# A change to a kernel

A Trainium2 kernel in raw Bass. Each change is traced through the code before it is run; then its result is given, and at the end why.

## The inputs

From the reference program:

~~~python
D_MODEL = 1024
BATCH = 1
SEQ = 512
DEPTH = 2
CHUNK = 64
MEM_LEN = 256
SGU_BLOCK = 128
A_GROUPS = 4
A_WIDTH = D_MODEL // 2
A_GROUP_DIM = A_WIDTH // A_GROUPS
POOL_WINDOWS = (2, 4, 8, 16)
B_WIDTH = D_MODEL // 2
B_GROUP_DIM = B_WIDTH // len(POOL_WINDOWS)
C_WIDTH = D_MODEL
CONV_K = 3
XATTN_HEADS = 4
XATTN_HEAD_DIM = D_MODEL // XATTN_HEADS
D_FF = ((8 * D_MODEL // 3 + 127) // 128) * 128
FFN_CONV_K = 3
LN_EPS = 1e-5
DEEPNORM_ALPHA = (2 * DEPTH) ** 0.25
DEEPNORM_BETA = (8 * DEPTH) ** -0.25
N_EVEN = (DEPTH + 1) // 2
N_ODD = DEPTH // 2
DEPTH_2 = 1
HEAD_DIM = 64
D_RWKV = 512
D_ATT = 512
D_MIX = D_RWKV + D_ATT
N_RWKV_HEADS = D_RWKV // HEAD_DIM
N_ATT_HEADS = D_ATT // HEAD_DIM
LORA_W = 64
LORA_A = 64
N_LEFT_CHUNKS = 8
BAND = (N_LEFT_CHUNKS + 1) * CHUNK
REL_CLIP = 128
N_REL = CHUNK + REL_CLIP
RMS_EPS = 1e-6
GN_EPS = 64e-5
D_SHIFT = 4 * D_RWKV + LORA_W + LORA_A
D_IN = D_SHIFT + 4 * D_ATT
_drawn_inputs = setup_inputs
def setup_inputs(seed=0):
    out = dict(first_inputs(seed))
    for name, value in second_inputs(seed + 1).items():
        if name != "x":
            out[name + "_2"] = value
    return out
def setup_inputs(seed=0):
    import zlib
    import numpy as np
    out = dict(_drawn_inputs(seed))
    spreads = {}
    factors = {'sgu_ln_g': 7.416,
     'sgu_ln_b': 8.0,
     'sgu_b': 2.964,
     'ffn_conv_b': 8.0,
     'b_ada_2': 4.616,
     'w2_2': 5.457,
     'k_k_2': 39.01,
     'k_a_2': 6.187,
     'lnx_g_2': 4.535,
     'lnx_b_2': 26.996,
     'q_norm_g_2': 8.0,
     'k_norm_g_2': 8.0,
     'rel_bias_2': 6.832}
    for name, (base, spread) in spreads.items():
        noise = np.random.default_rng([zlib.crc32(name.encode()), seed]).standard_normal(out[name].shape)
        drawn = base * np.exp(spread * noise) if base else spread * noise
        out[name] = jnp.asarray(drawn.astype(out[name].dtype))
    for name, factor in factors.items():
        out[name] = (out[name] * factor).astype(out[name].dtype)
    return out
~~~

## The kernel

This version passes the check below. Parts that the changes do not touch are left out, as marked.

~~~python
from contextlib import ExitStack
import concourse.bass as bass
from concourse import mybir
F = mybir.dt.float32
FR = mybir.dt.float32r
ALU = mybir.AluOpType
ACT = mybir.ActivationFunctionType
AX = mybir.AxisListType
P = 128
D = 1024
T = 512
DFF = 2816
ALPHA = 4.0 ** 0.25
NR = 4
NH = 5
# ... lines 16 to 27 left out
class Sig:
    def __init__(self, sem, step, engine, latest, counted):
        self.sem, self.step, self.engine, self.latest = sem, step, engine, latest
        self.counted, self.values, self.n = counted, {}, 0
    def up(self, *names):
        self.n += self.step
        for name in names:
            self.values[name] = self.n
        self.latest[self.engine] = (self.sem, self.n)
        return self.sem, self.step
    def at(self, name):
        return self.sem, 1 if self.counted is None else self.counted[name]
class Banks:
# ... lines 41 to 43 left out
    def take(self, name):
        i = self.idle.pop(0)
        self.former[name], self.holder[i], self.place[name] = self.holder.get(i), name, i
        return self.tiles[i]
    def back(self, *names):
        self.idle += [self.place[name] for name in names]
    def tile(self, name):
        return self.tiles[self.place[name]]
    def vacant(self, name):
        old = self.former[name]
        if old is None or self.counted is None:
            return []
        return [self.counted[old]]
    def empties(self, name, sig, *events):
        got = sig.up(*events)
        self.values[name] = (sig.sem, sig.n)
        return got
def build(nc, I, out):
    with ExitStack() as ctx:
# ... lines 63 to 72 left out
        SCR = sb("SCR", [P, 3136])
        CST = sb("CST", [P, 144])
        VEC = sb("VEC", [P, 384])
        SM = sb("SM", [P, 256])
# ... lines 77 to 82 left out
        VH, VL = [[sb(f"{name}{i}", [P, 2, 512]) for i in range(NH)] for name in ("VH", "VL")]
        LAST = sb("LAST", [P, 4096])
        PS = [ctx.enter_context(nc.psum_tensor(f"ps{i}", [P, 512], F)) for i in range(8)]
# ... lines 86 to 92 stand in the diff
        def semaphore(name):
            if name not in sems:
                sems[name] = ctx.enter_context(nc.semaphore(name))
            return sems[name]
        blank, counted = Blank(), None
        for engines in (None, nc):
            latest, sigs = {}, {}
            def sig(name, engine, step=1):
                if name not in sigs:
                    sigs[name] = Sig(semaphore(name), step, engine, latest, counted and counted[0][name])
# ... lines 103 to 109 stand in the diff
                counted = ({k: s.values for k, s in sigs.items()}, ps.values)
            else:
                block = ctx.enter_context(nc.Block())
                block.tensor(runs[0])
                block.vector(runs[1])
                block.scalar(runs[2])
# ... lines 116 to 122 stand in the diff
    stats = SM[:, 64:112].rearrange("p (t j s) -> p t j s", t=4, j=2)
    mv = SM[:, 112:120].rearrange("p (t s) -> p t s", s=2)
    vr, rs = SM[:, 120:124], SM[:, 124:128]
    def big(off, n, a=None):
        v = BIG[:, off:off + n]
        return v if a is None else v.rearrange("p (a b) -> p a b", a=a)
    def late(off, n, a=None):
        v = LATE[:, off:off + n] if off < 4096 else LAST[:, off - 4096:off - 4096 + n]
        return v if a is None else v.rearrange("p (a b) -> p a b", a=a)
    def k4(x):
        return x.rearrange("p (k n) -> p k n", k=4)
    vcol = {}
    for name, n in VEC_COLS:
        vcol[name] = sum(k for _, k in VEC_COLS[:len(vcol)])
# ... lines 137 to 211 left out
    n_in2, n_out2 = first["in2", "k"], first["out2", 0]
    raw_of = [i % NR for i in range(n_in2)] + [i % 3 for i in range(n_chunks - n_in2)]
    half_of = [(i + 1) % NH for i in range(n_in2)] + [i % 3 for i in range(n_out2 - n_in2)] + [0, 1, 2, 0, 1, 3, 4, 2]
    def before(places, i):
        return max((j for j in range(i) if places[j] == places[i]), default=None)
# ... lines 217 to 222 left out
    w_in = [sig(f"w_in{i}", "dma", 16) for i in range(NR)]
    w_hi, w_lo = sig("w_hi", "A"), sig("w_lo", "V")
    gemm, turn = sig("gemm", "PE"), sig("turn", "PE")
    x_hi, x_lo = sig("x_hi", "A"), sig("x_lo", "V")
    cst_in, vec_in = sig("cst_in", "dma", 16), sig("vec_in", "dma", 16)
    mem_in = [sig(f"mem_in{q}", "dma", 16) for q in range(2)]
    x_in = [sig(f"x_in{i}", "dma", 16) for i in range(5)]
# ... lines 230 to 237 stand in the diff
    mix_pe, mix_a, mix_v, mix_g = sig("mix_pe", "PE"), sig("mix_a", "A"), sig("mix_v", "V"), sig("mix_g", "G")
    xa_pe, xa_a, xa_v = sig("xa_pe", "PE"), sig("xa_a", "A"), sig("xa_v", "V")
    ffn_a, ffn_v = sig("ffn_a", "A"), sig("ffn_v", "V")
    ada_pe, ada_v, ada_g = sig("ada_pe", "PE"), sig("ada_v", "V"), sig("ada_g", "G")
    c_a = sig("c_act", "A")
    sum_in = {name: [sig(f"sum_{name}{g}", "dma", 16) for g in range(2)] for name in ("t1", "t2", "t3", "t4")}
    tok_out, tok_in = sig("tok_out", "dma", 16), [sig(f"tok_in{i}", "dma", 16) for i in range(3)]
    dn_a = sig("dn_a", "A")
    made = {"hi": 0, "lo": 0, "w": 0}
    def hi_to(e, n):
        while made["hi"] < min(n, n_chunks):
# ... lines 249 to 251 left out
            if before(half_of, i) is not None:
                e.wait_ge(*gemm.at(("used", before(half_of, i))))
            if half_of[i] > 2 and i >= n_out2:
                e.wait_ge(*x_lo.at(("y2", 7)))
            e.activation(halves_of(i)[0][:, :, 0:w], raw(i)[:, :, 0:w], ACT.Copy).then_inc(*w_hi.up(i))
# ... lines 257 to 266 left out
    def load_to(e, n):
        while made["w"] < min(n, n_chunks):
            i = made["w"]
            if before(raw_of, i) is not None:
                e.wait_ge(*w_lo.at(before(raw_of, i)))
# ... lines 272 to 288 left out
    def gemm_t(e, stage, nm, ntok=T, side=None, ready=None, order=(0, 1, 2, 3)):
        i0 = first[stage]
        bs = [ps.take((stage, m)) for m in range(nm)]
        for c in range(4):
            i = i0 + c
            wh, wl = halves_of(i)
            e.wait_ge(*w_lo.at(i))
            if ready and c == 0:
                for kt in range(2):
                    e.wait_ge(*ready(x_hi, kt))
                    for m in range(nm):
                        ms = slice(128 * m, 128 * m + 128)
                        if kt == 0:
                            for w in ps.vacant((stage, m)):
                                e.wait_ge(*w)
                        e.matmul(bs[m][:, 0:ntok], wh[:, kt, ms], XH[:, kt, 0:ntok], start=kt == 0, stop=False)
                        e.matmul(bs[m][:, 0:ntok], wl[:, kt, ms], XH[:, kt, 0:ntok], start=False, stop=False)
                    e.wait_ge(*ready(x_lo, kt))
                    for m in range(nm):
                        r = e.matmul(bs[m][:, 0:ntok], wh[:, kt, 128 * m:128 * m + 128], XL[:, kt, 0:ntok], start=False,
                                     stop=False)
                r.then_inc(*gemm.up(("used", i)))
                continue
            for m in range(nm):
                if c == 0:
                    for w in ps.vacant((stage, m)):
                        e.wait_ge(*w)
                for k in range(2):
                    kt = 2 * c + k
                    if ready and m == 0:
                        e.wait_ge(*ready(x_lo, kt))
                    ms = slice(128 * m, 128 * m + 128)
                    r = mm3(e, bs[m][:, 0:ntok], wh[:, k, ms], wl[:, k, ms], XH[:, kt, 0:ntok], XL[:, kt, 0:ntok],
                            kt == 0, kt == 7)
                    if kt == 7:
                        r.then_inc(*gemm.up((stage, m), *[("used", i)] * (m == nm - 1)))
                    elif m == nm - 1 and k == 1:
                        r.then_inc(*gemm.up(("used", i)))
                if side and m == 1:
                    side()
            if side:
                side()
        ps.back(*[(stage, m) for m in order[:nm]])
    def gemm_c(e, stage, nm, side=None, per=2, each=iter(())):
# ... lines 333 to 390 left out
            e.activation(VT[:, t, 256 * n:256 * n + 256], ps.tile(("kvv", l, n, t))[:, 0:256], ACT.Copy).then_inc(
                *ps.empties(("kvv", l, n, t), kv_out, ("v", l, n, t)))
    def gemm_late(e, stage, nm, turned, order=(0, 1, 2, 3), fill=None):
# ... lines 394 to 423 left out
    def gemm_n(e, stage, xs, nc4, nt=4, final=None, ready=None, side=None):
# ... lines 425 to 427 left out
        def part(c, t):
# ... lines 429 to 441 left out
            if c == nc4 - 1:
                r.then_inc(*gemm.up((stage, t), *[("used", i)] * (t == nt - 1)))
            elif t == nt - 1:
                r.then_inc(*gemm.up(("used", i)))
# ... lines 446 to 469 left out
    def turn_act(e, n, t, hi=XH, halves=(0, 1)):
        for q in halves:
            e.wait_ge(*turn.at((n, t, q)))
            e.activation(hi[:, 4 * q:4 * q + 4, 128 * t:128 * t + 128], k4(ps.tile((n, t, q))[:, :]),
                         ACT.Copy).then_inc(*x_hi.up((n, t, q)))
    def turn_dve(e, n, t, hi=XH, lo=XL, halves=(0, 1)):
        for q in halves:
            e.wait_ge(*x_hi.at((n, t, q)))
            e.tensor_tensor(lo[:, 4 * q:4 * q + 4, 128 * t:128 * t + 128], k4(ps.tile((n, t, q))[:, :]),
                            hi[:, 4 * q:4 * q + 4, 128 * t:128 * t + 128].bitcast(F),
# ... lines 480 to 486 stand in the diff
    vt = big(2048, 2048, 4)
    ca = SM[:, 188:196]
    cc = VEC[:, vcol["c"]:vcol["c"] + 8]
# ... lines 490 to 493 left out
    def x_hi_act(e, i):
        e.wait_ge(*x_in[i].at("x"))
        e.activation(XH[:, x_part(i), :], xt[:, x_part(i), :], ACT.Copy).then_inc(*x_hi.up(("x", i)))
# ... lines 497 to 500 left out
    def v0_hi_act(e, k):
        e.wait_ge(*v0_in[k].at("w"))
        e.activation(WH[half_of[0]][:, k, :], RAW[0][:, k, :], ACT.Copy).then_inc(*w_hi.up(("v0", k), *[0] * k))
# ... lines 504 to 509 left out
    def v_pe(e):
# ... lines 511 to 528 left out
        r.then_inc(*gemm.up(("used", i0)))
        for c in range(1, 4):
# ... lines 531 to 533 left out
            for t in range(4):
# ... lines 535 to 537 left out
                if c == 3:
                    r.then_inc(*gemm.up((n, t), *[("used", i0 + c)] * (t == 3)))
                elif t == 3:
                    r.then_inc(*gemm.up(("used", i0 + c)))
# ... lines 542 to 549 left out
    def start_act(e):
# ... lines 551 to 558 left out
        for q in range(2):
            e.wait_ge(*mem_in[q].at("mem"))
            e.activation(MH[:, mem_part(q), :], memt[:, mem_part(q), :], ACT.Copy).then_inc(*x_hi.up(("mem", q)))
# ... lines 562 to 566 left out
        for n in range(7):
            hi_to(e, first["kvk", 0, n] + NH)
# ... lines 569 to 577 stand in the diff
        for k in range(2):
            x_lo_dve(e, k)
# ... lines 580 to 585 left out
        for q in range(2):
            e.wait_ge(*x_hi.at(("mem", q)))
            e.tensor_tensor(ML[:, mem_part(q), :], memt[:, mem_part(q), :], MH[:, mem_part(q), :].bitcast(F),
# ... lines 589 to 598 left out
        e.wait_ge(*vec_in.at("vec"))
        e.wait_ge(*c_a.at("tanh"))
# ... lines 601 to 609 stand in the diff
    def start_pool(e):
        e.wait_ge(*mem_in[1].at("mem"))
        e.dma_start(lg, I["sgu_ln_g"][0].partition_broadcast(P)).then_inc(*mixw_in.up())
        e.dma_start(lb, I["sgu_ln_b"][0].partition_broadcast(P)).then_inc(*mixw_in.up())
        e.dma_start(wmT, I["sgu_w_t"]).then_inc(*mixw_in.up())
        e.dma_start(sgb, I["sgu_b"][0].partition_broadcast(P)).then_inc(*mixw_in.up())
        e.dma_start(pw, I["pool_w"][0].rearrange("g c d -> c g d")).then_inc(*mixw_in.up("mixw"))
        e.dma_start(VEC[:, :], I["vec"]).then_inc(*vec_in.up("vec"))
    def start_sync(e):
        xs_in, w = I["x_t"].rearrange("p (k n) -> p k n", n=T), I["ab_w_in"][4]
# ... lines 620 to 626 left out
        for q in range(2):
            load_to(e, NR + q)
            e.dma_start(memt[:, mem_part(q), :], I["mem_t"].rearrange("p (k n) -> p k n", n=256)[:, mem_part(q), :]).then_inc(
                *mem_in[q].up("mem"))
        load_to(e, NR + 4)
        e.dma_start(CST[:, :], I["cst"]).then_inc(*cst_in.up("cst"))
        load_to(e, first["ab", "u"] + 4)
        for t in range(4):
            e.dma_start(XR[:, t, :], I["x"][0][128 * t:128 * t + 128, :]).then_inc(*xr_in.up("x"))
# ... lines 636 to 662 left out
    def out_ln_pe(e, n, ready):
        def behind(t):
            e.wait_ge(*cst_in.at("cst"))
# ... lines 666 to 928 left out
    def cross_act(e, l, turned):
# ... lines 930 to 940 left out
        def keys(h):
# ... lines 942 to 946 left out
            e.activation(Kh[h], KT[:, 2 * h:2 * h + 2, :], ACT.Copy).then_inc(*xa_a.up(("kh", l, h)))
        def memory(h):
            c = slice(256 * h, 256 * h + 256)
            e.wait_ge(*kv_out.at(("v", l, h, 1)))
            e.activation(Vh[:, :, c], VT[:, :, c], ACT.Copy).then_inc(*xa_a.up(("vh", l, h, 0), ("vh", l, h, 1)))
        def memory_new(n):
            hi_to(e, first["kvv", l, n] + 2)
            for t in range(2):
                e.wait_ge(*gemm.at(("kvv", l, n, t)))
                e.activation(Vh[:, t, 256 * n:256 * n + 256], ps.tile(("kvv", l, n, t))[:, 0:256], ACT.Copy).then_inc(
# ... lines 957 to 960 left out
        for b in range(2):
            hi_to(e, first["q", l, b] + 4 + NH)
            for m in range(4):
                e.wait_ge(*gemm.at((("q", l, b), m)))
                e.activation(Qh[4 * b + m], ps.tile((("q", l, b), m))[:, :], ACT.Copy).then_inc(*xa_a.up(("qh", l, 4 * b + m)))
# ... lines 966 to 983 left out
        def turns(h):
            for mt in range(2):
# ... lines 986 to 988 left out
                e.activation(PTh[h % 2][:, mt, :], ps.tile(("pt", l, h, mt))[:, :], ACT.Copy).then_inc(
                    *xa_a.up(("pt", l, h, mt)))
        def values(h):
            for d in range(2):
                e.wait_ge(*xa_pe.at(("pv", l, h, d)))
                e.activation(XH[:, 2 * h + d, :], ps.tile(("pv", l, h, d))[:, :], ACT.Copy).then_inc(
# ... lines 995 to 1003 left out
        for h in range(1, 4):
            if h < 3:
# ... lines 1006 to 1013 stand in the diff
        def keys(h):
            e.wait_ge(*xa_a.at(("kh", l, h)))
            e.tensor_tensor(Kl[h], KT[:, 2 * h:2 * h + 2, :], Kh[h].bitcast(F), ALU.subtract).then_inc(*xa_v.up(("kl", l, h)))
        def memory(h):
            c = slice(256 * h, 256 * h + 256)
            e.wait_ge(*xa_a.at(("vh", l, h, 1)))
            e.tensor_tensor(Vl[:, :, c], VT[:, :, c], Vh[:, :, c].bitcast(F), ALU.subtract).then_inc(
                *xa_v.up(("vl", l, h, 0), ("vl", l, h, 1)))
        def memory_new(n):
            c = slice(256 * n, 256 * n + 256)
            for t in range(2):
                e.wait_ge(*xa_a.at(("vh", l, n, t)))
                e.tensor_tensor(Vl[:, t, c], ps.tile(("kvv", l, n, t))[:, 0:256], Vh[:, t, c].bitcast(F),
                                ALU.subtract).then_inc(*ps.empties(("kvv", l, n, t), xa_v, ("vl", l, n, t)))
# ... lines 1028 to 1074 left out
        scores(3)
        for h in range(1, 4):
            if h < 3:
# ... lines 1078 to 1085 stand in the diff
        return n * len(ADA) // 80
    def side_slots(engine):
        count = [0]
        def side():
            for step in range(ada_due(count[0]), ada_due(count[0] + 1)):
# ... lines 1091 to 1163 stand in the diff
            hi_to(e, first["kvk", 1, 1] + 1)
        turn_act(e, turned, 2)
        turn_act(e, turned, 3)
        if l == 0:
            keys_act(e, 1, 1)
        for nb in range(10):
# ... lines 1170 to 1183 left out
    def gate_act(e, l, nb, i):
# ... lines 1185 to 1189 left out
        e.activation(gp[i][:, 2:514], ps.tile(key)[:, :], ACT.Copy).then_inc(*ps.empties(key, ffn_a, ("g", l, j)))
    def gelu_act(e, l, nb, i):
        j = 2 * nb + i
        e.wait_ge(*ffn_v.at(("c", l, j)))
        e.activation(gc[i], gc[i], ACT.Gelu_apprx_tanh, bias=vec(f"fcb{l}", j)).then_inc(*ffn_a.up(("gelu", l, j)))
    def up_dve(e, l, turned):
        side = side_slots(ada_step_dve(e))
# ... lines 1197 to 1203 left out
        for nb in range(11):
# ... lines 1205 to 1242 left out
        e.tensor_tensor(hT[:, j, :], gc[i], ps.tile((("up", l, nb), i))[:, :], ALU.mult).then_inc(
            *ps.empties((("up", l, nb), i), ffn_v, ("h", l, j)))
# ... lines 1245 to 1252 left out
    def token_sums(e, l, k):
# ... lines 1254 to 1260 left out
        else:
            e.wait_ge(*gemm.at(("kvv", 1, 3, 1)))
# ... lines 1263 to 1265 left out
        e.tensor_tensor(a21, a21, a22, ALU.subtract).then_inc(*ffn_v.up(("s1", l, k)))
# ... lines 1267 to 1270 left out
    def token_out(e, l, k):
        pair_of, last = token_place(l)
        e.wait_ge(*ffn_v.at(("s", l, k)))
        e.dma_start(d_tok[l][k][:, 0:512], pair_of).then_inc(*tok_out.up())
        e.dma_start(d_tok[l][k][:, 512:768], last).then_inc(*tok_out.up((l, k)))
    def token_in(e, l, i):
        name, k = LOADED[i]
# ... lines 1278 to 1284 stand in the diff
        if name == "B":
            e.wait_ge(*tok_out.at((l, k)))
            e.dma_start(ring[i % 3], d_tok[l][k][:, 0:512]).then_inc(*tok_in[i % 3].up((l, i)))
        else:
            e.wait_ge(*tok_out.at((l, 10)))
            e.dma_start(ring[i % 3][:, 0:256 * pair(k)].rearrange("p (k n) -> p k n", n=256),
                        d_tok[l][2 * k:2 * k + pair(k), :, 512:768].rearrange("k p n -> p k n")).then_inc(
# ... lines 1292 to 1294 left out
    RINGED = [n for kind in ("AB", "D", "E") for n in range(2, 40) if ITEMS[n][0] in kind]
# ... lines 1296 to 1324 left out
    def item_hi(e, l, n):
        name, k = ITEMS[n]
        if n < 2:
            e.wait_ge(*(gemm.at(("kvv", 1, 3, 1)) if l else xa_pe.at(("pv", 0, 3, 1))))
# ... lines 1329 to 1333 left out
        else:
            e.wait_ge(*gemm.at(("used", first["ffn", l] + item_last(RINGED[RINGED.index(n) - 8]))))
        if name == "A":
            e.wait_ge(*ffn_v.at(("s1", l, k)))
        elif name in "BD":
# ... lines 1339 to 1342 left out
        e.activation(item_view(n, item_home(l, n)[0]), item_from(n), ACT.Copy).then_inc(*x_hi.up(("item", l, n)))
# ... lines 1344 to 1458 left out
    def down_act(e, l):
# ... lines 1460 to 1466 left out
        for s in range(34):
            if s == 20:
                for u in range(2):
                    e.wait_ge(*gemm.at(("down", l, 1, u)))
                    e.activation(U[u], ps.tile(("down", l, 1, u))[:, :], ACT.Copy).then_inc(
# ... lines 1472 to 1479 left out
        hi_to(e, n_in2)
        square_act(e, 0)
        xn_act(e, 0)
# ... lines 1483 to 1490 stand in the diff
        n, i0 = ("ffn", l), first["ffn", l]
        limit = n_in2 if l else n_chunks
        def x(t, j):
# ... lines 1494 to 1564 left out
                item_lo(e, l, m)
        row_end(0)
# ... lines 1567 to 1582 stand in the diff
            xn_dve(e, 3)
            return
# ... lines 1585 to 1595 left out
    s1, ss, rq = SM[:, 172:180], SM[:, 180:184], SM[:, 184:188]
    xn = big(0, 4096, 4)
    rms_a, rms_v, rms_g = sig("rms_a", "A"), sig("rms_v", "V"), sig("rms_g", "G")
    def square_act(e, t):
# ... lines 1600 to 1602 left out
        e.activation(SCR[:, 0:1024], XR[:, t, :], ACT.Square, accum_out=ss[:, t:t + 1]).then_inc(*rms_a.up(("sq", t)))
    def xn_act(e, t):
        e.wait_ge(*rms_g.at(t))
        e.activation(xn[:, t, :], XR[:, t, :], ACT.Copy, scale=rq[:, t:t + 1]).then_inc(*rms_a.up(("xn", t)))
    def xn_dve(e, t):
        e.wait_ge(*rms_g.at(t))
        e.tensor_scalar(xn[:, t, :], XR[:, t, :], rq[:, t:t + 1], None, ALU.mult).then_inc(*rms_v.up(("xn", t)))
# ... lines 1610 to 1613 left out
        e.tensor_tensor(rq[:, t:t + 1], ss[:, t:t + 1], nhalf[:, 0:1], ALU.pow).then_inc(*rms_g.up(t))
    def early_pool(e):
# ... lines 1616 to 1626 stand in the diff
        return x.rearrange("p (a b) -> p a b", a=4)
    def flat(x):
        return x[:, :, :].rearrange("p a b -> p (a b)")
    h_pe, h_a, h_v = sig("h_pe", "PE"), sig("h_a", "A"), sig("h_v", "V")
    p2_pe, p2_a, p2_v, p2_g = sig("p2_pe", "PE"), sig("p2_a", "A"), sig("p2_v", "V"), sig("p2_g", "G")
    at_pe, at_a, at_v, at_g = sig("at_pe", "PE"), sig("at_a", "A"), sig("at_v", "V"), sig("at_g", "G")
    spx, spg, spb = sig("spill_x", "dma", 16), sig("spill_g", "dma", 16), sig("spill_b", "dma", 16)
    back_x, back_y = sig("back_x", "dma", 16), sig("back_y", "dma", 16)
    cb_in, sm_in = sig("cb_in", "dma", 16), sig("sm_in", "dma", 16)
    hs = [SCR[:, 512 * i:512 * i + 512] for i in range(4)]
    R, K, Vt = v4(B[4]), v4(B[5]), v4(L[0])
    GS = [SCR[:, 1536 + 512 * i:2048 + 512 * i] for i in range(3)]
# ... lines 1639 to 1656 stand in the diff
        for t in range(4):
            e.wait_ge(*(rms_a if t < 2 else rms_v).at(("xn", t)))
            for k in range(8):
                if t == 0:
                    for w in ps.vacant(("h", k)):
                        e.wait_ge(*w)
                for _ in range(1 + again.get((t, k), 0)):
                    r = e.transpose(ps.tile(("h", k))[:, 128 * t:128 * t + 128], xn[:, t, 128 * k:128 * k + 128], ident)
# ... lines 1665 to 1678 stand in the diff
        def affine(k):
            e.wait_ge(*h_pe.at(k))
            if k >= 4:
                e.wait_ge(*x_lo.at(("h2", k - 4)))
            e.activation(hs[k % 4], ps.tile(("h", k))[:, :], ACT.Identity, scale=s1[:, k:k + 1],
                         bias=mod[:, k:k + 1]).then_inc(*ps.empties(("h", k), h_a, k))
        for k in range(8):
# ... lines 1686 to 1688 left out
            e.activation(XH[:, k, :], hs[k % 4], ACT.Copy).then_inc(*x_hi.up(("h2", k)))
            if k == 1:
                hi_to(e, n_in2 + 3)
    def h_rows_dve(e):
# ... lines 1693 to 1699 stand in the diff
            e.wait_ge(*h_pe.at(k))
            if k >= 4:
                e.wait_ge(*x_lo.at(("h2", k - 4)))
            e.tensor_scalar(hs[k % 4], ps.tile(("h", k))[:, :], s1[:, k:k + 1], mod[:, k:k + 1], ALU.mult,
# ... lines 1704 to 1736 left out
    def norm_qk_act(e, i):
        for n in range(12):
            if n < 4:
# ... lines 1740 to 1745 left out
                e.wait_ge(*p2_a.at(("qkv", i, n)))
# ... lines 1747 to 1841 left out
    def att_act_run(e):
# ... lines 1843 to 1849 left out
        def turned(k):
# ... lines 1851 to 1854 left out
            e.activation(PTa[h % 2][:, 0:q + 1, 128 * q:128 * q + 128],
                         ps.tile(("ap", k))[:, 0:128 * (q + 1)].rearrange("p (m n) -> p m n", n=128),
                         ACT.Copy).then_inc(*ps.empties(("ap", k), at_a, ("ap", k)))
        yield from att_turns(scores, nothing, turned, nothing)
    def att_dve_run(e):
        def scores(n):
            i = n % 8
            for k in (n, n + 1):
# ... lines 1863 to 1866 left out
                if k < 4:
                    e.wait_ge(*p2_g.at("bias"))
# ... lines 1869 to 1873 left out
                if lo:
                    e.tensor_scalar(s[:, 0:lo], b[:, 0:lo], 0.125, bias(h, 0, 1), ALU.mult, ALU.add).then_inc(*at_v.up())
# ... lines 1876 to 1888 left out
        def values(j):
# ... lines 1890 to 1894 left out
            e.wait_ge(*p2_v.at(("ag", j)))
            e.scalar_tensor_tensor(out=sga[j], in0=sga[j], scalar=0.5, in1=ps.tile(("av", j))[:, :], op0=ALU.mult,
# ... lines 1897 to 1904 stand in the diff
    MU = {"r": 0, "k": 4, "v": 8, "g": 12, "w": 16}
    omu = SM[:, 64:81]
    HOME = {name: [x[:, m, :] for m in range(4)] for name, x in (("r", R), ("k", K), ("v", Vt))}
# ... lines 1908 to 1910 left out
    PER = {"r": 2, "v": 2}
    QKV = {"aq": (0, qtok), "ak": (1, ktok), "av": (2, va)}
    def shift_act(e, name, m):
        j, key = MU[name] + m, (("in2", name), m)
        e.wait_ge(*p2_v.at("omu"))
# ... lines 1916 to 1918 left out
        e.activation(HOME[name][m], ps.tile(key)[:, :], ACT.Copy, scale=omu[:, j:j + 1]).then_inc(
            *p2_a.up(("shift", name, m)))
    def shift_dve(e, name, m):
        o, key = HOME[name][m][:, 1:512], (("in2", name), m)
        e.wait_ge(*p2_a.at(("shift", name, m)))
        e.scalar_tensor_tensor(out=o, in0=ps.tile(key)[:, 0:511], scalar=vec("mu", MU[name] + m), in1=o, op0=ALU.mult,
                               op1=ALU.add).then_inc(*ps.empties(key, p2_v, (name, m)))
    def side_of(name, run, norm, late, closing):
# ... lines 1927 to 1933 left out
        def side():
# ... lines 1935 to 1944 left out
    def dense_pe(e, run, norm, late, closing):
# ... lines 1946 to 1950 left out
        for name in BESIDE:
            side = side_of(name, run, norm, late, closing)
# ... lines 1953 to 1956 left out
    def silu_act(e, m):
        if m:
            e.wait_ge(*p2_v.at(("gated", m - 1)))
        e.wait_ge(*p2_v.at(("g", m)))
        e.activation(GS[2], GS[m % 2], ACT.Tanh, scale=0.5).then_inc(*p2_a.up(("g", m)))
    def silu_dve(e, m):
        e.wait_ge(*p2_a.at(("g", m)))
# ... lines 1964 to 1999 left out
    def dense_act(e, run, norm, late, closing):
# ... lines 2001 to 2009 left out
        for name in BESIDE:
            side, per = side_of(name, run, norm, late, closing), PER.get(name, 4)
# ... lines 2012 to 2026 left out
    def dense_dve(e, run, norm, late, closing):
# ... lines 2028 to 2038 left out
        for name in BESIDE:
            side, per = side_of(name, run, norm, late, closing), PER.get(name, 4)
# ... lines 2041 to 2055 left out
    def dense_pool(e, run, norm, late, closing):
        next(run)
        for name in BESIDE:
            side = side_of(name, run, norm, late, closing)
# ... lines 2060 to 2135 left out
    def prep_act(e):
# ... lines 2137 to 2142 left out
        for mp in range(2):
# ... lines 2144 to 2146 left out
            for m in (2 * mp, 2 * mp + 1):
                for half, dst in ((0, LW), (1, TA)):
                    e.wait_ge(*pr_pe.at(("lora", m, half)))
                    e.activation(dst[:, m, :], ps.tile(("lora", m, half))[:, :], ACT.Tanh, scale=0.5,
                                 bias=hv[:, 4 * half + m:4 * half + m + 1]).then_inc(
# ... lines 2152 to 2155 left out
        for m in range(4):
            e.wait_ge(*pr_a.at(("lora", m, 1)))
            e.activation(X0[:, m, :], TA[:, m, :], ACT.Identity, scale=hka[:, m:m + 1],
                         bias=oka[:, m:m + 1]).then_inc(*pr_a.up(("x0", m)))
# ... lines 2160 to 2285 left out
    def b3(key, at=0, n=4):
# ... lines 2287 to 2293 left out
    def places(lv):
# ... lines 2295 to 2537 left out
            e.tensor_tensor(Y0[t][pp, 0:256], Y0[t][pp, 0:256], ps.tile(("by", c))[pp, 0:256], ALU.add).then_inc(*st_v.up())
            e.tensor_tensor(Y0[t][pp, 256:512], Y0[t][pp, 256:512], ps.tile(("by", c))[other, 256:512],
                            ALU.add).then_inc(*ps.empties(("by", c), st_v, ("y", c)))
# ... lines 2541 to 2713 left out
    def second_pe(e):
        late = behind(4, att_pe_run(e))
# ... lines 2716 to 2727 left out
    def second_act(e):
        late = behind(4, att_act_run(e))
# ... lines 2730 to 2746 left out
    def second_dve(e):
        late = behind(4, att_dve_run(e))
# ... lines 2749 to 2834 left out
    def gpsimd(e):
        e.memset(one, 1.0).then_inc(*ada_g.up("one"))
        start_pool(e)
        ab_pool(e)
        for l in range(2):
            for name, after, g, b in (("mix", "xa", "ln_xa_g", "ln_xa_b"), ("xa", "ffn", "ln_ffn_g", "ln_ffn_b"),
# ... lines 2841 to 2865 left out
                if k < 2:
                    e.wait_ge(*ln_v.at(((name, l), 3)))
                    load_gb(e, (after, k), I[g][k], I[b][k])
# ... lines 2869 to 2872 left out
        second_pool(e)
    def sync(e):
# ... lines 2875 to 2881 stand in the diff
            for c in range(4):
# ... lines 2883 to 2890 stand in the diff
        for m in range(4):
            load_to(e, first["in2", "g"] + m + 7)
# ... lines 2893 to 2916 left out
    up = inputs["ffn_w_up"].reshape(2, 4, 2, P, 2, 11, 256).transpose(0, 5, 1, 3, 2, 4, 6)
# ... lines 2918 to 2935 left out
def constants():
    import numpy as np
    cst = np.zeros((128, 144), np.float32)
# ... lines 2939 to 2944 left out
    cb = np.zeros((128, 1312), np.float32)
    cb[:, 0:64] = s < q
    cb[:, 64:128] = s <= q
    cb[:, 128:192] = level(s, q, 1)
    cb[:, 192:256] = level(q, s, 1) | (s == q)
    for i in range(1, 6):
        cb[:, 192 + 64 * i:256 + 64 * i] = level(s, q, 1 << i) | (s == q)
    cb[:, 576:640] = s == q
    cb[:, 640:768] = t[:, None] // 64 == t[None, :] // 64
    for m in range(4):
        for p in range(2):
            cb[64 * p:64 * p + 64, 768 + 8 * m + 2 * m + p] = 1
# ... lines 2957 to 2963 stand in the diff
    from concourse import mybir as _mybir
    from concourse.bass_utils import run_bass_kernel_spmd as _run
    nc = _bacc.Bacc("TRN2", target_bir_lowering=False, num_devices=1)
    arrays, I = {}, {}
    for name in _INS:
        arrays[name] = _np.ascontiguousarray(inputs[name])
    inputs = {name: _np.asarray(a) for name, a in inputs.items()}
    arrays.update(panels_of(inputs))
    arrays["x_t"] = panels(inputs["x"][0].T, T, 0).reshape(4, P, 1024).transpose(1, 0, 2).reshape(P, 8 * T)
    arrays["mem_t"] = panels(inputs["mem"][0].T, 256, 0).transpose(1, 0, 2).reshape(P, 2048)
# ... lines 2974 to 2980 stand in the diff
    o = nc.dram_tensor("out0", (1, 512, 1024), F, kind="ExternalOutput").ap()
    build(nc, I, o)
    r = _run(nc, [arrays], core_ids=[0])
    return r.results[0]["out0"]
~~~

## The check

Each version is built for the chip and then run in the instruction-level simulator with its race detector on. The run must end, and the outputs must be finite and agree with the reference within bounds. A version can fail by a data race, a semaphore race, a deadlock, NaN or inf, wrong values, a read of memory that it has not written, or a refusal by the build. The simulator fills memory that was never written with NaN and refuses most reads of bytes that still belong to an earlier tile.

## Change 1, to the kernel above

~~~diff
--- before.py
+++ after.py
@@ -86,7 +86,6 @@
         d_x = nc.dram_tensor("spill_x", (P, 4096), F, kind="Internal").ap()
         d_g = nc.dram_tensor("spill_g", (P, 2048), F, kind="Internal").ap()
         d_b = nc.dram_tensor("spill_b", (P, 2048), F, kind="Internal").ap()
-        d_rel = nc.dram_tensor("rel_padded", (8, 384), F, kind="Internal").ap()
         d_sum = [nc.dram_tensor(f"weight_sums{l}", (11, P, 4, 512), F, kind="Internal").ap() for l in range(2)]
         d_tok = [nc.dram_tensor(f"token_sums{l}", (11, P, 768), F, kind="Internal").ap() for l in range(2)]
         sems = {}
@@ -103,7 +102,7 @@
                 return sigs[name]
             ps = Banks(PS, counted and counted[1])
             runs = programs(nc, I, out, sig, ps, latest, XR, XH, XL, RAW, WH, WL, VH, VL, MH, ML, GB, BIG, BIGR, LATE, LATER, LAST, SCR, SCRR,
-                            CST, VEC, SM, d_x, d_g, d_b, d_rel, d_sum, d_tok)
+                            CST, VEC, SM, d_x, d_g, d_b, d_sum, d_tok)
             if engines is None:
                 for run in runs:
                     run(blank)
@@ -116,7 +115,7 @@
                 block.gpsimd(runs[3])
                 block.sync(runs[4])
 def programs(nc, I, out, sig, ps, latest, XR, XH, XL, RAW, WH, WL, VH, VL, MH, ML, GB, BIG, BIGR, LATE, LATER, LAST, SCR, SCRR, CST,
-             VEC, SM, d_x, d_g, d_b, d_rel, d_sum, d_tok):
+             VEC, SM, d_x, d_g, d_b, d_sum, d_tok):
     ident = CST[:, 0:128]
     invc = CST[:, 128:144]
     nhalf = SM[:, 0:32]
@@ -230,8 +229,8 @@
     v0_in = [sig(f"v0_in{k}", "dma", 16) for k in range(2)]
     xr_in = sig("xr_in", "dma", 16)
     gb_in, mixw_in = sig("gb_in", "dma", 16), sig("mixw_in", "dma", 16)
-    rel_in, rel_out, early_in = [sig(n, "dma", 16) for n in ("rel_in", "rel_out", "early_in")]
-    ada_in = [sig(f"ada_in{i}", "dma", 16) for i in range(4)]
+    early_in, bias_in = sig("early_in", "dma", 16), sig("bias_in", "dma", 16)
+    ada_in = [sig(f"ada_in{i}", "dma", 16) for i in range(3)]
     kv_out = sig("kv_out", "A")
     start_v = sig("start_v", "V")
     ln_v, ln_g = sig("ln_v", "V"), sig("ln_g", "G")
@@ -480,7 +479,6 @@
                             ALU.subtract).then_inc(*ps.empties((n, t, q), x_lo, (n, t, q)))
     xt, memt, zero = big(0, 4096, 8), big(7264, 2048, 8), big(9312, 256)
     KT, VT = late(0, 2048, 8), late(2048, 2048, 2)
-    rp = big(11500, 384)[0:8, :]
     wmT = big(9824, 512, 4)
     lg, lb = SCR[:, 0:512], SCR[:, 512:1024]
     sgb, pw = big(10336, 512, 4), big(10848, 512, 4)
@@ -569,9 +567,6 @@
             keys_act(e, 0, n)
         e.wait_ge(*vec_in.at("vec"))
         e.activation(ca, cc, ACT.Tanh, scale=0.5).then_inc(*c_a.up("tanh"))
-        e.dma_start(rp[:, 127:319], I["rel_rev"]).then_inc(*rel_in.up("rel"))
-        e.wait_ge(*start_v.at("rel"))
-        e.dma_start(d_rel, rp).then_inc(*rel_out.up("rel"))
     def start_dve(e):
         e.memset(zero, 0.0).then_inc(*start_v.up("zero"))
         e.memset(nhalf, -0.5).then_inc(*start_v.up("nhalf"))
@@ -601,9 +596,6 @@
         e.tensor_scalar(ca, ca, 0.5, 0.5, ALU.mult, ALU.add).then_inc(*start_v.up("half"))
         e.wait_ge(*start_v.at("half"))
         e.tensor_tensor(ca, ca, cc, ALU.mult).then_inc(*start_v.up("silu"))
-        e.wait_ge(*rel_in.at("rel"))
-        e.tensor_copy(rp[:, 0:127], rp[:, 127:128].broadcast_to([8, 127])).then_inc(*start_v.up())
-        e.tensor_copy(rp[:, 319:384], rp[:, 318:319].broadcast_to([8, 65])).then_inc(*start_v.up("rel"))
     def load_gb(e, name, g, b):
         e.dma_start(GB[:, 0:D], g.partition_broadcast(P)).then_inc(*gb_in.up())
         e.dma_start(GB[:, 1024:1024 + D], b.partition_broadcast(P)).then_inc(*gb_in.up(name))
@@ -1006,8 +998,6 @@
                 turns(h + 1)
             values(h)
     def cross_dve(e, l, turned):
-        if l == 0:
-            e.wait_ge(*rel_out.at("rel"))
         lo_to(e, first["kvk", l, 6 if l else 7] + 1)
         turn_dve(e, turned, 2)
         turn_dve(e, turned, 3)
@@ -1078,8 +1068,9 @@
                 turns(h + 1)
             values(h)
     mod = SM[:, 148:172]
-    ada = [late(1024 * i, 1024, 2) for i in range(4)]
-    accs = [SCR[:, 2056:2568]] * 5 + [ada[0][:, 0, :]]
+    ada = [late(1024 * i, 1024, 2) for i in range(3)]
+    ada_slot = [a % 3 for a in range(23)] + [0]
+    accs = [late(at, 512) for at in (7168, 7680, 3072, 3584)] + [SCR[:, 2056:2568], ada[2][:, 0, :]]
     one = SM[:, 56:57]
     ADA = [(nb, k) for nb in range(6) for k in range(12)]
     def ada_due(n):
@@ -1091,73 +1082,58 @@
                 engine(*ADA[step])
             count[0] += 1
         return side
-    def ada_step_pe(e):
-        def step(nb, k):
-            if nb > 3:
-                return
-            if k == 10:
-                b = ps.take(("ada", nb))
-                for w in ps.vacant(("ada", nb)):
-                    e.wait_ge(*w)
-                e.wait_ge(*ada_g.at("one"))
-                ada_sums(e, nb, b, 0)
-            elif k == 11:
-                ps.back(("ada", nb))
-        return step
     def ada_sums(e, nb, b, at):
         e.wait_ge(*ada_v.at(("acc", nb, 7)))
         for m in range(4):
             r = e.matmul(b[:, at + m:at + m + 1], accs[nb][:, 128 * m:128 * m + 128], one, start=True, stop=True)
         r.then_inc(*ada_pe.up(nb))
-    def ada_gate_pe(e):
-        b = ps.take(("ada", 4))
-        for w in ps.vacant(("ada", 4)):
+    def ada_mod_pe(e, *blocks):
+        at = blocks[0]
+        b = ps.take(("ada", at))
+        for w in ps.vacant(("ada", at)):
             e.wait_ge(*w)
-        for nb in (4, 5):
-            ada_sums(e, nb, b, 4 * nb - 16)
-        ps.back(("ada", 4))
-    def ada_gate_dve(e):
-        e.wait_ge(*ada_pe.at(5))
-        e.tensor_tensor(mod[:, 16:24], VEC[:, vcol["ba"] + 16:vcol["ba"] + 24], ps.tile(("ada", 4))[:, 0:8],
-                        ALU.add).then_inc(*ps.empties(("ada", 4), ada_v, ("mod", 5)))
+        e.wait_ge(*ada_g.at("one"))
+        for nb in blocks:
+            ada_sums(e, nb, b, 4 * (nb - at))
+        ps.back(("ada", at))
+    def ada_mod_dve(e, *blocks):
+        at, n = blocks[0], 4 * len(blocks)
+        e.wait_ge(*ada_pe.at(blocks[-1]))
+        e.tensor_tensor(mod[:, 4 * at:4 * at + n], VEC[:, vcol["ba"] + 4 * at:vcol["ba"] + 4 * at + n],
+                        ps.tile(("ada", at))[:, 0:n], ALU.add).then_inc(*ps.empties(("ada", at), ada_v, ("mod", blocks[-1])))
     def ada_step_dve(e):
         def step(nb, k):
             a, acc = 4 * nb + k // 2, accs[nb]
             if k == 0:
                 if nb == 0:
                     e.wait_ge(*xa_a.at(("e", 1, 3, 1)))
-                elif nb < 5:
-                    e.wait_ge(*ada_pe.at(nb - 1))
-                e.wait_ge(*ada_in[a % 4].at(a))
+                    e.wait_ge(*gemm.at(("kvv", 1, 3, 1)))
+                e.wait_ge(*ada_in[ada_slot[a]].at(a))
                 e.wait_ge(*start_v.at("silu"))
-                e.tensor_scalar(acc, ada[a % 4][:, 0, :], ca[:, 0:1], None, ALU.mult).then_inc(*ada_v.up(("acc", nb, 0)))
+                e.tensor_scalar(acc, ada[ada_slot[a]][:, 0, :], ca[:, 0:1], None, ALU.mult).then_inc(*ada_v.up(("acc", nb, 0)))
             elif k < 8:
-                e.wait_ge(*ada_in[a % 4].at(a))
+                e.wait_ge(*ada_in[ada_slot[a]].at(a))
                 e.wait_ge(*ada_v.at(("acc", nb, k - 1)))
-                e.scalar_tensor_tensor(out=acc, in0=ada[a % 4][:, k % 2, :], scalar=ca[:, k:k + 1], in1=acc, op0=ALU.mult,
+                e.scalar_tensor_tensor(out=acc, in0=ada[ada_slot[a]][:, k % 2, :], scalar=ca[:, k:k + 1], in1=acc, op0=ALU.mult,
                                        op1=ALU.add).then_inc(*ada_v.up(("acc", nb, k)))
-            elif k == 11 and nb < 4:
-                e.wait_ge(*ada_pe.at(nb))
-                e.tensor_tensor(mod[:, 4 * nb:4 * nb + 4], VEC[:, vcol["ba"] + 4 * nb:vcol["ba"] + 4 * nb + 4],
-                                ps.tile(("ada", nb))[:, 0:4], ALU.add).then_inc(*ps.empties(("ada", nb), ada_v, ("mod", nb)))
         return step
     def ada_load(e, a):
-        if a < 4:
+        old = before(ada_slot, a)
+        if old is None:
             e.wait_ge(*xa_pe.at(("pv", 1, 3, 1)))
         else:
-            e.wait_ge(*ada_v.at(("acc", (a - 4) // 4, 2 * (a % 4) + 1)))
-        e.dma_start(ada[a % 4], I["w_ada_2"][a].rearrange("p (k n) -> p k n", n=512)).then_inc(
-            *ada_in[a % 4].up(a))
+            e.wait_ge(*ada_v.at(("acc", old // 4, 2 * (old % 4) + 1)))
+        e.dma_start(ada[ada_slot[a]], I["w_ada_2"][a].rearrange("p (k n) -> p k n", n=512)).then_inc(
+            *ada_in[ada_slot[a]].up(a))
     hT = big(0, 11264, 22)
     gp = [SCR[:, 514 * i:514 * i + 514] for i in range(2)]
     gc = [SCR[:, 1028 + 512 * i:1540 + 512 * i] for i in range(2)]
     def up_pe(e, l, turned):
-        side = side_slots(ada_step_pe(e)) if l else None
         if l == 0:
             keys_pe(e, 1, 0)
         gemm_late(e, ("up", l, 0), 4, turned, (2, 0, 3, 1), None if l else lambda: keys_pe(e, 1, 1))
         for nb in range(1, 11):
-            gemm_t(e, ("up", l, nb), 4, side=side, order=(2, 0, 3, 1) if nb < 10 else (2, 3))
+            gemm_t(e, ("up", l, nb), 4, order=(2, 0, 3, 1) if nb < 10 else (2, 3))
     def up_act(e, l, turned):
         if l == 0:
             keys_act(e, 1, 0)
@@ -1278,7 +1254,6 @@
         if i >= 3:
             e.wait_ge(*x_lo.at(("item", l, ITEMS.index(LOADED[i - 3]))))
         elif l == 0:
-            e.wait_ge(*rel_out.at("rel"))
             e.wait_ge(*xa_pe.at(("pv", 0, 3, 1)))
         else:
             e.wait_ge(*xa_pe.at(("pv", 1, 3, 1)))
@@ -1483,8 +1458,6 @@
         hi_to(e, n_in2 + 2)
         square_act(e, 1)
         square_act(e, 2)
-        for m in (0, 1, 3):
-            bias_act(e, m)
         xn_act(e, 1)
         square_act(e, 3)
     def down_dve(e, l):
@@ -1567,16 +1540,16 @@
         lo_to(e, i0 + 35 + NH)
         row(1)
         if l:
-            e.wait_ge(*ada_v.at(("mod", 3)))
-            e.scalar_tensor_tensor(out=s1, in0=mod[:, 8:16], scalar=1.0, in1=VEC[:, vcol["ng"]:vcol["ng"] + 8],
-                                   op0=ALU.add, op1=ALU.mult).then_inc(*rms_v.up("s1"))
             for t in range(2, 4):
                 row(t)
                 if t == 2:
                     row_end(1)
                 else:
-                    bias_dve(e, 2)
-                    ada_gate_dve(e)
+                    ada_mod_dve(e, 0, 1, 2, 3)
+                    ada_mod_dve(e, 4, 5)
+                    e.wait_ge(*ada_v.at(("mod", 3)))
+                    e.scalar_tensor_tensor(out=s1, in0=mod[:, 8:16], scalar=1.0, in1=VEC[:, vcol["ng"]:vcol["ng"] + 8],
+                                           op0=ALU.add, op1=ALU.mult).then_inc(*rms_v.up("s1"))
                 row_end(t)
             lo_to(e, n_in2 + 1)
             xn_dve(e, 2)
@@ -1616,11 +1589,7 @@
         e.wait_ge(*gemm.at(("used", first["ffn", 1] + 3)))
         e.wait_ge(*x_lo.at(("item", 1, ITEMS.index(("D", 3)))))
         e.dma_start(w2a2[0:64, :], I["w2_2"][0]).then_inc(*early_in.up())
-        e.dma_start(w2a2[64:128, :], I["a2_2"][0]).then_inc(*early_in.up())
-        e.wait_ge(*rel_out.at("rel"))
-        e.dma_start(L[3].rearrange("p (h k) -> p h k", h=8),
-                    bass.AP(tensor=d_rel.tensor, offset=0, ap=[[1, 128], [384, 8], [1, 256]])).then_inc(*early_in.up())
-        e.dma_start(exch, I["cstd"]).then_inc(*early_in.up("early"))
+        e.dma_start(w2a2[64:128, :], I["a2_2"][0]).then_inc(*early_in.up("early"))
     B = [big(2048 * i, 2048) for i in range(6)]
     L = [late(2048 * i, 2048) for i in range(4)]
     def v4(x):
@@ -1639,18 +1608,12 @@
     wd, w2a2 = L[2][:, 0:512], L[2][:, 512:1024]
     qtok, ktok = [L[3][:, 512 * t:512 * t + 512] for t in range(4)], [VL[3 + t // 2][:, t % 2, :] for t in range(4)]
     va, sga = ktok, [L[0][:, 0:512], L[0][:, 512:1024], RAW[3][:, 0, :], RAW[3][:, 1, :]]
-    exch = SCR[:, 2600:2728]
     def bias(h, at, to):
         return flat(VH[3 + h // 4])[:, 256 * (h % 4) + at:256 * (h % 4) + to]
     def h_rows_pe(e):
         e.wait_ge(*early_in.at("early"))
-        for m in range(4):
-            b = ps.take(("bias", m))
-            for w in ps.vacant(("bias", m)):
-                e.wait_ge(*w)
-            e.matmul(b[:, :], exch, L[3][:, 512 * m:512 * m + 512], start=True, stop=True).then_inc(*p2_pe.up(("bias", m)))
-        ps.back(*[("bias", m) for m in range(4)])
-        ada_gate_pe(e)
+        ada_mod_pe(e, 0, 1, 2, 3)
+        ada_mod_pe(e, 4, 5)
         for k in range(8):
             ps.take(("h", k))
         again = {(1, 7): 6, (3, 7): 10}
@@ -1665,14 +1628,6 @@
                 if t == 3:
                     r.then_inc(*h_pe.up(k))
         ps.back(*[("h", k) for k in range(8)])
-    def bias_act(e, m):
-        e.wait_ge(*p2_pe.at(("bias", m)))
-        e.activation(VH[3 + m // 2][:, m % 2, :], ps.tile(("bias", m))[:, :], ACT.Copy).then_inc(
-            *ps.empties(("bias", m), p2_a, ("bias", m)))
-    def bias_dve(e, m):
-        e.wait_ge(*p2_pe.at(("bias", m)))
-        e.tensor_copy(VH[3 + m // 2][:, m % 2, :], ps.tile(("bias", m))[:, :]).then_inc(
-            *ps.empties(("bias", m), p2_v, ("bias", m)))
     def h_rows_act(e):
         e.dma_start(d_x, XR[:, :, :].rearrange("p a b -> p (a b)")).then_inc(*spx.up("x"))
         e.wait_ge(*rms_v.at("s1"))
@@ -1693,7 +1648,6 @@
         def low(k):
             e.wait_ge(*x_hi.at(("h2", k)))
             e.tensor_tensor(XL[:, k, :], hs[k % 4], XH[:, k, :].bitcast(F), ALU.subtract).then_inc(*x_lo.up(("h2", k)))
-        e.wait_ge(*rel_out.at("rel"))
         e.wait_ge(*rms_v.at("s1"))
         e.wait_ge(*rms_a.at(("sq", 3)))
         def affine(k):
@@ -1897,8 +1851,10 @@
                                    op1=ALU.mult).then_inc(*ps.empties(("av", j), at_v, ("y", j)))
         yield from att_turns(scores, normed, nothing, values)
     def mask_pool(e):
-        e.wait_ge(*p2_a.at(("bias", 3)))
-        e.wait_ge(*p2_v.at(("bias", 2)))
+        e.wait_ge(*gemm.at(("used", n_in2 - 1)))
+        for i in range(2):
+            e.dma_start(VH[3 + i][:, :, :], I["bias_t"].rearrange("p (i a n) -> p i a n", i=2, a=2)[:, i]).then_inc(*bias_in.up(i))
+        e.wait_ge(*bias_in.at(1))
         for i in range(2):
             e.memset(VH[3 + i][0:64, :, :].rearrange("p a (b k) -> p (a b) k", k=256)[:, :, 192:256],
                      -1e30).then_inc(*p2_g.up("bias"))
@@ -2875,7 +2831,7 @@
         ahead = NH + NR
         start_sync(e)
         load_to(e, first["up", 1, 0] + ahead)
-        for a in range(4):
+        for a in range(3):
             ada_load(e, a)
         slot = 0
         for nb in range(1, 11):
@@ -2883,8 +2839,9 @@
                 for half in range(2):
                     for step in range(ada_due(slot), ada_due(slot + 1)):
                         b, k = ADA[step]
-                        if k < 8 and k % 2 and 4 * b + k // 2 + 4 < 24:
-                            ada_load(e, 4 * b + k // 2 + 4)
+                        a = 4 * b + k // 2
+                        if k < 8 and k % 2 and a in (*range(20), 21):
+                            ada_load(e, min(a + 3, 23))
                     slot += 1
                     if half == 0:
                         load_to(e, first["up", 1, nb] + c + 1 + ahead)
@@ -2957,7 +2914,11 @@
             cb[2 * m + p, 800 + 128 * m + 64 * p:800 + 128 * m + 64 * p + 64] = 1
     cc = np.ones(512, np.float32)
     cc[0::64] = 0
-    return {"cst": cst, "cstb": cb, "cstc": cc, "cstd": np.ascontiguousarray(np.eye(128, dtype=np.float32)[::-1])}
+    return {"cst": cst, "cstb": cb, "cstc": cc}
+def bias_of(rel):
+    import numpy as np
+    places = np.clip(254 - 127 + np.arange(128)[:, None] - np.arange(256)[None, :] + 64, 0, 191)
+    return np.ascontiguousarray(rel[:, places].transpose(1, 0, 2).reshape(128, 2048))
 def kernel(**inputs):
     import numpy as _np
     import concourse.bacc as _bacc
@@ -2974,7 +2935,7 @@
     arrays.update({name: _np.ascontiguousarray(arrays[name]) for name in ("x_t", "mem_t")})
     arrays["sgu_w_t"] = _np.ascontiguousarray(inputs["sgu_w"][0].transpose(2, 0, 1))
     arrays["vec"] = columns_of(inputs)
-    arrays["rel_rev"] = _np.ascontiguousarray(inputs["rel_bias_2"][0, :, ::-1])
+    arrays["bias_t"] = bias_of(inputs["rel_bias_2"][0])
     arrays.update(constants())
     for name, a in arrays.items():
         I[name] = nc.dram_tensor(name, a.shape, _mybir.dt.from_np(a.dtype), kind="ExternalInput").ap()
~~~

### Trace

1. Hunks in order.
- `d_rel` leaves the DRAM tensors and both signatures.
- Semaphores: `rel_in`, `rel_out` and `ada_in3` go; `bias_in` arrives.
- `rp` (BIG 11500 to 11884), its ACT DMAs and its two DVE copies go.
- The `rel_out` waits go from `cross_dve`, `token_in`, `early_pool` and `h_rows_dve`.
- `ada` shrinks to 3 slots, with `ada_slot`; `accs` becomes six separate places.
- `ada_step_pe` and `ada_gate_*` become `ada_mod_pe` and `ada_mod_dve`; `up_pe` loses its side work.
- `down_act` and `down_dve` lose the bias copies; `s1` moves behind row 3.
- `early_pool` loses two DMAs; `exch` and the four bias matmuls go.
- `mask_pool` loads VH[3] and VH[4] from `bias_t`.
- `sync` changes its `ada_load` schedule.
- The host side gains `bias_of` and drops `cstd` and `rel_rev`.

2. Is the host table the same as the chip's old one? In the old code `rp[j]` is `rel_rev[clip(j-127,0,191)]`, that is `rel[clip(318-j,0,191)]`. The AP read row p as j = p+k, and `exch` flipped p to 127-p. So bias[p,k] = rel[clip(191+p-k,0,191)]. The new `254 - 127 + p - k + 64` is 191+p-k, with the same clip. `rel[:, places]` is (8,128,256), transposed to (128,8,256), flat 2048. Equal, element by element.

3. Layout in VH. `"p (i a n) -> p i a n"` with i=2, a=2 gives n=512, and slice i is [128,2,512]. The old copy put L[3] columns 512m at `VH[3+m//2][:, m%2]`, so head h is at 256*(h%4) of VH[3+h//4]. `bias(h, ...)` reads that place. The source is DRAM and the destination SBUF, with contiguous rows, so the DMA is legal.

4. May the DMA overwrite VH[3..4]? It waits `gemm.at(("used", n_in2 - 1))`. Does that name exist? Chunk n_in2-1 sits in half n_in2%5. Every half 0 to 4 is used again later (0 to 2 by in2, 3 and 4 by the tail list), and `hi_to` waits on the last holder, so "used" is recorded. Matmuls complete in program order, so earlier users are finished if marks come in chunk order; the down marks are left out. The next writers of halves 3 and 4 have i >= n_out2 and wait for `("y2", 7)`.

5. Semaphore `bias_in`: two DMAs of 16 in flight together, one wait at 32. Only the full total is waited on, so partial counts cannot satisfy it. The memsets follow and raise `p2_g` "bias"; `att_dve_run` waits `p2_g.at("bias")`. Readers are behind both writers. `early_in` drops two increments, and "early" is now on the last remaining DMA, so its wait is again the full count.

6. Removed `rel_out` waits: what did they protect? `rp` in BIG and `d_rel`. Neither has an access left. `token_in` keeps `xa_pe.at(("pv", 0, 3, 1))`; `h_rows_dve` keeps `s1` and `sq`.

7. Load schedule. Initial loads are a=0,1,2. The trip at a=0 loads 3 into slot 0, waiting acc(0,1). Middle, a=10: load 13, slot 1, old=10, wait acc(2,5). a=19 loads 22 (slot 1, old 19). a=20 loads nothing. a=21 loads 23 into slot 0, old 21, wait acc(5,3). That is 3+20+1 = 24 loads, each once. Every load after the initial three waits for the DVE step of the same slot index, and DVE's next block is already loaded, so no cycle arises. Each slot semaphore has one DMA in flight.

8. Accumulator 5 is `ada[2][:, 0, :]`. At nb=5, k=0 uses a=20, slot 2, and multiplies in place over identical addresses. k=1 reads row 1 of slot 2. k=2..7 use slots 0, 1, 0. No later load touches slot 2, since 23 was diverted to 0. It stays intact.

9. Accumulators 0 to 3. late(7168) and late(7680) are LAST[3072:4096]; late(3072) and late(3584) are the old slot 3, LATE[3072:4096]. The first write waits for `("e",1,3,1)` and the added `gemm.at(("kvv", 1, 3, 1))`, the same wait that items 0 and 1 and `token_sums` use for l=1. VT is in LATE[2048:4096], and its old replacement waited on pv(1,3,1). Block 2 comes many steps into up, after DVE has turned the cross output. The block starts appear ordered.

10. Do these bytes survive until `h_rows_pe` reads them? Formerly one SCR accumulator served blocks 0 to 4 and was summed at once for blocks 0 to 3; now four more live through all of down. Old `early_pool` wrote all of L[3], late 6144 to 8192, after `("D", 3)` and used ffn+3; that write is gone. qtok, also L[3], comes after h. The ring had waited for `rel_out`, which points to BIG near 11500, not to LAST. `item_home` and `token_place` for l=1 are left out. If an item's home reached LAST 3072 or LATE 3072, an accumulator would be lost; no printed line says so. This remains open. SCR[2056:2568] was already held to this point for block 4.

11. `ada_mod_pe(0..3)`: one bank, 16 columns, each matmul with start=True and stop=True. The Trainium skill's PSUM page says that a starting matmul clears bits, not data, so earlier columns remain; nothing accumulates. The second call takes the next idle bank. DVE waits `ada_pe.at(3)` and then `at(5)`, adds [0:16] to mod 0:16 and [0:8] to mod 16:24. `empties` is keyed ("ada",0) and ("ada",4), the names taken. `one` is waited for by `ada_g.at("one")`.

12. Banks and cycles. Old PE took five banks (four bias, one ada) while DVE stood at this same point of row 3; the new code takes two, so it needs no later release. All eight are back before `("h", k)`, and h waits through `vacant` for the DVE additions. PE needs "early" from Pool; both waits before those DMAs are on early down work.

13. `s1` moved: it reads mod 8:16 after `ada_v.at(("mod", 3))`. The printed readers, `h_rows_act` and `h_rows_dve`, wait by name, and the counts are rebuilt by the blank pass. xn 2 and 3 follow it on DVE. Nothing printed before row 3 ends needs `s1`.

14. Correction to step 4's scope: Pool reaches `mask_pool` later than the rms powers. Its wait is on down's matmuls, which do not depend on rms, so this placement does not block.

15. Weighing: index arithmetic, counts, banks and bias values all agree. The riskiest new access is the long life of `accs` at late(7168) and late(3072) through down. Its start is closed by the `("e", 1, 3, 1)` wait, while its survival rests on left-out homes. The forecast is a pass, with that reservation.

Verdict before the run: it passes the check (chance of passing: 77 in 100).

### Result

The version passed the check. It also gave the right result on a Trainium2 chip.

## Why change 1 passed

A near version failed with a semaphore race:

~~~text
SemaphoreRace: Pool (I-17721) waits for semaphore $125 bias_in >= 16, which can be met by Pool (I-17718) (incremented it to 16) and also by Pool (I-17719) (incremented it to 32): on hardware the wait may pass after either.
~~~

From that version to this one:

~~~diff
--- before.py
+++ after.py
@@ -1855,6 +1855,6 @@
         for i in range(2):
             e.dma_start(VH[3 + i][:, :, :], I["bias_t"].rearrange("p (i a n) -> p i a n", i=2, a=2)[:, i]).then_inc(*bias_in.up(i))
+        e.wait_ge(*bias_in.at(1))
         for i in range(2):
-            e.wait_ge(*bias_in.at(i))
             e.memset(VH[3 + i][0:64, :, :].rearrange("p a (b k) -> p (a b) k", k=256)[:, :, 192:256],
                      -1e30).then_inc(*p2_g.up("bias"))
~~~

The easiest place to break is the new bias load in `mask_pool`. Both DMAs are issued before any wait on `bias_in`, and both raise that one semaphore, by 16 each, to 32. The rule that decides it is stated by the message and by the Trainium skill's DMA page: a DMA runs on up to 16 engines that finish independently, so with two in flight on one semaphore an intermediate count does not tell which data has landed.

The line that keeps it right is `e.wait_ge(*bias_in.at(1))`. `up(1)` is the second increment, so the wait is for 32, which only both complete loads can give. It stands before either memset of `VH[3 + i]`.

The near version had `e.wait_ge(*bias_in.at(i))` inside the second loop instead. Its first trip waited for 16. The message names that wait, I-17721, as one that either I-17718 or I-17719 can meet. The memset of VH[3] could then start while that buffer was still being filled, and the load could land over the -1e30 mask. That consequence on a chip is not run.

The DMAs themselves wait for `gemm.at(("used", n_in2 - 1))`, and the later readers for `p2_g.at("bias")`. The table matches the old one: both give rel[clip(191+p-k, 0, 191)].

The trace in hindsight. The forecast was right. Step 5 decided it: two increments of 16 and a single wait at 32, the very point on which the near version failed. Recounted: 3+20+1 = 24 loads, block 5 on slots 2, 0, 1, 0, and two PSUM banks against five before. Step 10 and the end of step 15 rested on left-out lines, the homes of the layer 1 items and token sums; step 4 also left the down marks unseen. The pass settles the doubt over the accumulators at `late(7168)` and `late(3072)` for the checker, whose race detector stayed silent, and the chip run gave the right result.

To carry over. When a change loads several buffers by DMAs that are in flight together on one semaphore, check that every wait on it is for the full total of those issued; a wait for the first DMA's share can be met by the other.
